# A change to a kernel

A Trainium2 kernel in raw Bass. Each change is traced through the code before it is run; then its result is given, and at the end why.

## The inputs

From the reference program:

~~~python
D_MODEL = 1024
BATCH = 1
SEQ = 1024
DEPTH = 1
DEC_BATCH = 8
DEC_SEQ = 1
PAST_LEN = 2048
PAGE_SIZE = 128
MLA_HEADS = 8
MLA_Q_RANK = 256
MLA_KV_RANK = 128
MLA_NOPE_DIM = 64
MLA_ROPE_DIM = 32
MLA_V_DIM = 64
MLA_LATENT = MLA_KV_RANK + MLA_ROPE_DIM
DIL_PATTERNS = ((128, 1), (512, 4), (2048, 16))
DIL_GROUP_HEADS = 4
DIL_HEADS = DIL_GROUP_HEADS * len(DIL_PATTERNS)
DIL_HEAD_DIM = 64
D_FF = 2816
ROPE_THETA = 10000.0
RMS_EPS = 1e-6
Q_BLOCK = 128
N_BRANCHES = 2
IN_SPLITS = (MLA_Q_RANK, MLA_KV_RANK, MLA_ROPE_DIM,
             DIL_HEADS * DIL_HEAD_DIM, DIL_HEADS * DIL_HEAD_DIM, DIL_HEADS * DIL_HEAD_DIM,
             N_BRANCHES * D_MODEL)
IN_COLS = sum(IN_SPLITS)
kernel_name = "mla_dilated_gated_macaron_step"
~~~

The reference program's inputs, by name, type and shape:

~~~text
x_prompt: float32 [1, 1024, 1024]
x_sample: float32 [8, 1, 1024]
cache_mla: float32 [1, 160, 128, 160]
cache_win0: float32 [1, 8, 128, 2, 4, 64]
cache_win1: float32 [1, 8, 512, 2, 4, 64]
cache_win2: float32 [1, 8, 2048, 2, 4, 64]
page_table: int32 [8, 16]
norm_ffn1: float32 [1, 1024]
ffn1_w_gate: float32 [1, 1024, 2816]
ffn1_w_up: float32 [1, 1024, 2816]
ffn1_w_down: float32 [1, 2816, 1024]
norm_mix: float32 [1, 1024]
w_in: float32 [1, 1024, 4768]
b_gate: float32 [1, 2048]
mla_q_norm: float32 [1, 256]
mla_kv_norm: float32 [1, 128]
mla_w_uq: float32 [1, 256, 768]
mla_w_uk: float32 [1, 128, 8, 64]
mla_w_uv: float32 [1, 128, 8, 64]
w_o_mla: float32 [1, 512, 1024]
w_o_dil: float32 [1, 256, 1024]
w_out: float32 [1, 1024, 1024]
norm_ffn2: float32 [1, 1024]
ffn2_w_gate: float32 [1, 1024, 2816]
ffn2_w_up: float32 [1, 1024, 2816]
ffn2_w_down: float32 [1, 2816, 1024]
norm_final: float32 [1024]
~~~

## The kernel

This version passes the check below. Parts that the changes do not touch are left out, as marked.

~~~python
from contextlib import ExitStack
import numpy as np
import concourse.bass as bass
from concourse import mybir
F32 = mybir.dt.float32
F32R = mybir.dt.float32r
BF16 = mybir.dt.bfloat16
U16 = mybir.dt.uint16
I32 = mybir.dt.int32
ALU = mybir.AluOpType
ACT = mybir.ActivationFunctionType
AX = mybir.AxisListType.X
P = 128
# ... lines 14 to 16 left out
NS = 8
TOK = SEQ + NS
PAST = 2048
# ... lines 20 to 28 left out
GH = 4
# ... lines 30 to 32 left out
MH = 8
NPG = PAST // P
LAT = 160
MSCALE = float(96 ** -0.5)
DSCALE = float(HD ** -0.5)
# ... lines 38 to 42 left out
U_MIX = U_GATE + 16
# ... lines 44 to 47 left out
RAW = 2
# ... lines 49 to 59 left out
NREC = 8
class Tally:
    def __init__(self, sem):
        self.sem, self.k = sem, 0
    def by(self, instruction):
        instruction.then_inc(self.sem, 1)
        self.k += 1
        return self.k
def build(nc, io):
    with ExitStack() as ctx:
        def sem(name):
            return ctx.enter_context(nc.semaphore(name))
        def sb(name, shape, dt=F32):
            return ctx.enter_context(nc.sbuf_tensor(name, shape, dt))
        rope_m = sb("rope_m", [P, TOK])
        gains = sb("gains", [P, N_GAIN])
        ident = sb("ident", [P, P])
# ... lines 77 to 83 stand in the diff
        bias_col = sb("bias_col", [P, 2])
        st_negm = sb("st_negm", [P, 8])
        st_max = sb("st_max", [P, 8])
        st_den = sb("st_den", [P, 8])
        st_rden = sb("st_rden", [P, 8])
        qs_all = sb("qs_all", [P, MH, NS])
        samp = sb("samp", [P, 4 * NG, NS])
        ckv_s = sb("ckv_s", [P, NS])
        kr_s = sb("kr_s", [32, NS])
        osd = sb("osd", [P, 2, NS])
        m32 = sb("m32", [P, 3, TW])
        base = (nc.sbuf_base + 31) // 32 * 32
        ARENA = 197856
        sb("arena", [P, (ARENA + 32) // 4])
        def at(offset, name, shape, dt=F32):
            n = 4
            for s in shape[1:]:
                n *= s
            assert offset % 32 == 0 and offset + n <= ARENA, (name, offset, n)
            return nc.alloc_sbuf_tensor_at(name, shape, dt, offset=base + offset)
# ... lines 104 to 140 left out
        v_pair = [at(24704, "v_pair0", [P, 8, P]), at(57472, "v_pair1", [P, 8, P])]
        probsT = [at(28800, "probsT0", [P, 2, 6, 256]), at(41088, "probsT1", [P, 2, 8, 256])]
        probs = [at(61568, "probs0", [P, 1024]), at(74304, "probs1", [P, 1024])]
# ... lines 144 to 169 stand in the diff
        u_d = at(73984, "u_d", [NS * GH, 3, NG * HD])
        n_d = at(76288, "n_d", [NS * GH, 16])
        qk_n = at(76352, "qk_n", [NS * GH, NG * HD])
# ... lines 173 to 194 left out
        ps = ctx.enter_context(nc.psum_tensor("ps", [P, 8, 512], F32))
# ... lines 196 to 262 left out
        dec_landed = sem("dec_landed")
        x_kept = sem("x_kept")
        x_back = sem("x_back")
# ... lines 266 to 279 stand in the diff
        dd_v = sem("dd_v")
        dd_act = sem("dd_act")
        dd_pool = sem("dd_pool")
# ... lines 283 to 320 left out
        def add_square(eng, V, q, t, m):
# ... lines 322 to 332 left out
            V.tensor_tensor(acc[:, tile(t)], other, sq[:, e % 4, 0:w], ALU.add).then_inc(acc_done, 1)
        def lower(eng, V, q, t, m):
            e = KD * t + m
            eng.wait_ge(u_hi_done, 24 * q + e + 1)
            V.tensor_tensor(u_lo[:, m, tile(t)], xn[:, e % 3, 0:TILES[t][1]], u_hi[:, m, tile(t)].bitcast(F32),
                            ALU.subtract).then_inc(u_ready, 1)
        def group_tile(g, n):
            s, per = STRIDE[g], SEQ // P // STRIDE[g]
            first = n // per + (n % per) * P * s
# ... lines 342 to 370 left out
        def filler(S):
            i, s = divmod(S, 16)
            j = None
            first = 4 if i == 0 else 0
            if i < 3 and first <= s < first + 10:
                j = 10 * (i + 1) + s - first
# ... lines 377 to 380 left out
                           4: (4 * i - 1, (6, 7))})
            k, kbs = pv.get(s, (None, ()))
            return j, k, kbs
# ... lines 384 to 389 stand in the diff
        V_SLOT = [U_V % RING, (U_V + 1) % RING, (U_V + 2) % RING, (U_V + 3) % RING]
        def by_sequence(z):
            return z.rearrange("p (b x) -> p b x", x=136)[:, :, 0:MH].rearrange("p b h -> p h b")
        DD_N, DD_T, DD_X, DD_P, DD_LAST = 8, 9, 10, 11, 12
        DD_PARTS = {DD_LAST: range(0, 3), DD_LAST + 2: range(3, 6), DD_LAST + 4: range(6, NS)}
# ... lines 395 to 399 left out
        def _(sp):
# ... lines 401 to 403 left out
            def shift_window(g, first, n):
# ... lines 405 to 443 left out
            for p in range(4):
# ... lines 445 to 449 left out
                with sp.Fori(0, NPG) as j:
                    for k in range(2):
                        page = sp.value_load(pages[0:1, bass.ds(2 * j + (2 * NPG * p + k), 1)], min_val=0,
# ... lines 453 to 470 left out
            sp.wait_ge(latn_read, NS)
            for b in range(NS):
                sp.dma_start(q_b[:, b], io["q_nat"][b:b + 1].to_broadcast([P, NG * 256])).then_inc(kvd_landed[b], 16)
# ... lines 474 to 524 left out
            first = U_MIX + RAW + KD
            with sp.Fori(0, N1) as i:
                for k in range(4):
                    sp.wait_ge(split_done, 4 * i + (first + k - RAW + 1))
# ... lines 529 to 533 left out
            with sp.Fori(0, n_loop) as i:
                for k in range(4):
                    sp.wait_ge(split_done, 4 * i + (first + k - RAW + 1))
# ... lines 537 to 548 left out
        def _(pool):
            def split_unit(n, s, landed, used, to=None):
# ... lines 551 to 554 left out
                nc.gpsimd.tensor_tensor(hi, raw[:, s % RAW], zero[:].to_broadcast([P, UW]),
                                        ALU.add).then_inc(w_hi_done, 1)
                pool.wait_ge(w_hi_done, n + 1)
                nc.gpsimd.tensor_tensor(lo, raw[:, s % RAW], hi.bitcast(F32), ALU.subtract).then_inc(split_done, 1)
            nc.gpsimd.memset(zero[:], 0.0).then_inc(cleared, 1)
# ... lines 560 to 593 left out
            assert U_GATE % RING == 0 and (U_V - 2) % RING == 0
            assert (U_PROJ + 2) % RING == 0 and U_MIX % RING == 0 and U_FFN2 % RING == 0
            for i in range(4):
# ... lines 597 to 599 left out
                nc.gpsimd.tensor_tensor(pw_hi[:], pw_raw[:], zero[:].to_broadcast([P, PW]),
                                        ALU.add).then_inc(pw_hi_done, 1)
                pool.wait_ge(pw_hi_done, i + 1)
                nc.gpsimd.tensor_tensor(pw_lo[:], pw_raw[:], pw_hi[:].bitcast(F32),
                                        ALU.subtract).then_inc(pw_split, 1)
            pool.wait_ge(pv_ready, 16)
# ... lines 606 to 616 stand in the diff
                if b >= 2:
                    pool.wait_ge(dd_v, b - 1)
                nc.gpsimd.tensor_tensor(qk_d[:, b % 2], kv_d[:, :, b, 0:256],
                                        q_b[:, b].rearrange("p (g c) -> p g c", g=NG), ALU.mult).then_inc(dd_pool, 1)
# ... lines 621 to 626 left out
        def _(pe):
            mm = nc.tensor.matmul
            def mm3(out, wh, wl, xh, xl, start, stop):
                a = mm(out, wh, xh, start=start, stop=False)
                mm(out, wh, xl, start=False, stop=False)
                return a, mm(out, wl, xh, start=False, stop=stop)
            def norm(q, t):
# ... lines 634 to 636 left out
                mm(ps[:, t, 0:TILES[t][1]], ones[:], acc[:, tile(t)], start=True, stop=True).then_inc(ss_ready, 1)
# ... lines 638 to 814 left out
            def scores(S):
# ... lines 816 to 823 left out
                for a in range(0, n + 1, 4):
                    w = min(4, n + 1 - a) * P
                    bank = 2 * (S % 2) + a // 4
# ... lines 827 to 880 left out
                    transposes(S - 1)
            values(14, (4, 5))
            transposes(N_MLA - 1)
# ... lines 884 to 901 stand in the diff
            pe.wait_ge(dec_landed, 32)
            pe.wait_ge(qs_kept, 10)
            for h in range(MH):
# ... lines 905 to 951 stand in the diff
                    pe.wait_ge(dd_v, N_DDS)
                    for g in range(NG):
                        last = nc.tensor.transpose(DD_S[g], s_d[:, g], ident[:])
                    dd.by(last)
                if s == DD_P:
                    pe.wait_ge(dd_v, N_DDP)
                    for g in range(NG):
                        last = nc.tensor.transpose(ps[:, 6, 256 + g * 32:256 + (g + 1) * 32], p_d[:, g],
                                                   ident[0:32, 0:32])
                    dd.by(last)
                if s in DD_PARTS:
                    pe.wait_ge(go_kept, s - 2)
                    pe.wait_ge(dd_v, N_DDP + 1)
                    first, end = GH * DD_PARTS[s][0], GH * (DD_PARTS[s][-1] + 1)
# ... lines 966 to 977 left out
            def gscores(s):
# ... lines 979 to 987 left out
                for j in (0, 2, 1, 3):
                    h = SLOT_HEAD[j]
                    rows = slice(64 * (h % 2), 64 * (h % 2) + 64)
# ... lines 991 to 993 left out
                for half in range(2):
                    out = ps[:, 2 * (s % 2) + half, :].rearrange("p (j c) -> p j c", j=2)[:, :, 0:w]
                    last = mm(out, identb[:], mask.unsqueeze(1).to_broadcast([P, 2, w]), start=False, stop=True,
                              skip_group_check=True)
# ... lines 998 to 1065 left out
            for m in range(KD):
# ... lines 1067 to 1069 left out
                for t in range(NT):
                    j = NT * m + t
                    bank = 2 * ((j + 2) % 3)
# ... lines 1073 to 1108 left out
        def _(act):
# ... lines 1110 to 1123 left out
            def upper(q, t, m):
                if q < 3:
                    e = KD * t + m
                    act.wait_ge(xn_done, 24 * q + e + 1)
                    A(u_hi[:, m, tile(t)], xn[:, e % 3, 0:TILES[t][1]], ACT.Copy).then_inc(u_hi_done, 1)
# ... lines 1129 to 1170 left out
            def hidden(f, c, par, p):
                for t in range(NT):
# ... lines 1173 to 1181 left out
                    A(h_hi[:, par, c, tile(t)], h32[:, b, 0:w], ACT.Copy).then_inc(h_hi_done, 1)
# ... lines 1183 to 1198 left out
            for t in range(NT):
                for c in range(2):
                    act.wait_ge(proj_ready, 2 * t + c + 1)
                    A(cq[:, c, tile(t)], ps[:, 3 * c + t, 0:TILES[t][1]], ACT.Copy).then_inc(act_read, 1)
            for c in range(2, N_CHUNK):
                if c == 3:
                    continue
                for t in range(NT):
                    w = TILES[t][1]
                    act.wait_ge(proj_ready, 3 * c + t + 1)
                    bank = 3 * (c % 2) + t
                    if c == 2:
                        A(ckv[:, tile(t)], ps[:, bank, 0:w], ACT.Copy).then_inc(act_read, 1)
# ... lines 1212 to 1243 left out
            for k in range(2):
                for t in range(NT):
# ... lines 1246 to 1249 left out
                    bank = t if k == 0 else (3, 0, 1)[t]
# ... lines 1251 to 1267 left out
            for k in range(2):
                A(cq_hi[:, k], cq[:, k], ACT.Copy).then_inc(c_hi_done, 1)
            A(ckv_hi[:], ckv[:], ACT.Copy).then_inc(c_hi_done, 1)
            act.wait_ge(c_ready, 2)
            def rope_rows(par, h, r):
                A(kT[par][h][r:r + 32], kr[64:96, 0:SEQ], ACT.Copy).then_inc(kT_rope, 1)
# ... lines 1274 to 1276 left out
            A(ckv_s[:], ckv[:, SEQ:TOK], ACT.Copy).then_inc(kT_rope, 1)
            A(kr_s[:], kr[64:96, SEQ:TOK], ACT.Copy).then_inc(kT_rope, 1)
            P0 = 3 * N_CHUNK
            A0 = n_act_read(15, 2)
            for i in range(4):
                for k in range(4):
# ... lines 1283 to 1287 left out
                    for t in range(NT):
                        w = TILES[t][1]
                        act.wait_ge(proj_ready, 12 * i + (P0 + 3 * k + t + 1))
                        A(stage[:, slot, tile(t)], ps[:, 3 * (k % 2) + t, 0:w], ACT.Sigmoid,
                          bias=bias_col[:, k % 2:k % 2 + 1]).then_inc(act_read, 1)
# ... lines 1293 to 1295 left out
            def projected(j):
# ... lines 1297 to 1299 left out
                bank = (7 if i > 0 else 6 + e if e < 2 else 6 if e == 8 else e - 2)
                act.wait_ge(pj_ready, j + 1)
                if e < 2:
                    A(kT[i % 2][0][0:64, 512 * e:512 * e + 512], ps[0:64, bank, :], ACT.Copy).then_inc(pj_act, 1)
                elif e < 8:
                    h, t = divmod(e - 2, NT)
                    A(qT[i % 2][h][0:64, tile(t)], ps[0:64, bank, 0:TILES[t][1]], ACT.Copy).then_inc(pj_act, 1)
# ... lines 1307 to 1309 left out
            def exponential(S):
# ... lines 1311 to 1315 left out
                A(probs[S % 2][:, 0:w], ps[:, 2 * (S % 2):2 * (S % 2) + 2, :].rearrange("p a c -> p (a c)")[:, 0:w],
                  ACT.Exp, bias=st_negm[:, S % 8:S % 8 + 1], scale=MSCALE,
                  accum_out=st_den[:, S % 8:S % 8 + 1]).then_inc(probs_done, 1)
            def copy_odd(S):
# ... lines 1320 to 1322 left out
                for gr in GROUP_OF[s]:
                    if gr % 2:
# ... lines 1325 to 1328 left out
                        A(probsT[k % 2][:, h, a:a + w, (n % 2) * P:(n % 2) * P + P],
                          ps[:, 5, 0:w * P].rearrange("p (k c) -> p k c", k=w), ACT.Copy).then_inc(pT_odd, 1)
# ... lines 1331 to 1359 left out
            act.wait_ge(pT_ready, 24 * 4)
            act.dma_start(wukT[:], io["wukT"]).then_inc(dec_landed, 16)
            act.dma_start(wuv[:], io["wuv"]).then_inc(dec_landed, 16)
# ... lines 1363 to 1388 stand in the diff
            def dsampled(s):
                if s == DD_X:
                    act.wait_ge(dd_v, N_DDX)
                    for g in range(NG):
                        dda.by(A(p_d[:, g], DD_S[g], ACT.Exp, bias=n_d[:, 5:6], scale=DSCALE,
                                 accum_out=n_d[:, 6 + g:7 + g]))
                    dda.by(A(n_d[:, 10:13], n_d[:, 0:3], ACT.Exp, bias=n_d[:, 5:6], scale=DSCALE,
                             accum_out=n_d[:, 9:10]))
            def gcopy_odd(s):
# ... lines 1398 to 1400 left out
                A(gprobsT[:, s % 2, 512:1024].rearrange("p (j c) -> p j c", j=2)[:, :, 0:w],
                  ps[:, 5, :].rearrange("p (j c) -> p j c", j=2)[:, :, 0:w], ACT.Copy).then_inc(gT_odd, 1)
            act.wait_ge(om_done, OM_ALL)
            for s in range(24):
# ... lines 1405 to 1408 left out
                for j in range(GH):
                    last = A(gprobs[:, s % 2, 256 * j:256 * j + w],
                             ps[:, 2 * (s % 2) + j // 2, 256 * (j % 2):256 * (j % 2) + w], ACT.Exp,
                             bias=rec[:, s % NREC, 256 + j:257 + j], scale=DSCALE,
                             accum_out=rec[:, s % NREC, 260 + j:261 + j])
# ... lines 1414 to 1418 left out
            A(wgt[:], wgt[:], ACT.Exp).then_inc(cb_act, 1)
            for k in range(4):
                half, c = divmod(k, 2)
                act.wait_ge(oa_ready, k + 1)
                A(od_hi[:, c, half * 512:half * 512 + 512], ps[:, 2 * c + half, :], ACT.Copy).then_inc(od_hi_done, 1)
            A(od_hi[:, :, SEQ:TOK], osd[:], ACT.Copy).then_inc(od_hi_done, 1)
            for j in range(NT * KD):
                m, t = divmod(j, NT)
                act.wait_ge(merged, j + 1)
                A(m_hi[:, m, tile(t)], m32[:, j % 3, 0:TILES[t][1]], ACT.Copy).then_inc(m_hi_done, 1)
# ... lines 1429 to 1432 left out
        def _(dve):
            V = nc.vector
            def reciprocal(q, t):
                dve.wait_ge(std_done, 3 * q + t + 1)
                V.reciprocal(rstd[:, tile(t)], rstd[:, tile(t)]).then_inc(r_done, 1)
            def normalize(q, t, m):
# ... lines 1439 to 1446 left out
                V.scalar_tensor_tensor(dst, x[:, m, tile(t)], gains[:, G_NORM[q] + m:G_NORM[q] + m + 1],
                                       rstd[:, tile(t)], ALU.mult, ALU.mult).then_inc(xn_done, 1)
# ... lines 1449 to 1475 left out
            def hidden(f, c, par, between=None):
                for t in range(NT):
# ... lines 1478 to 1483 left out
                    V.tensor_tensor(h32[:, b, 0:w], ps[:, 3 + t, 0:w], silu[:, b, 0:w], ALU.mult).then_inc(h_mul, 1)
# ... lines 1485 to 1487 left out
                    V.tensor_tensor(h_lo[:, par, c, tile(t)], h32[:, b, 0:w], h_hi[:, par, c, tile(t)].bitcast(F32),
                                    ALU.subtract).then_inc(h_ready, 1)
            def add_down_block(p, j, m, t):
                dve.wait_ge(down_ready, 24 * p + (j + 2))
                V.scalar_tensor_tensor(x[:, m, tile(t)], ps[:, 6 + j % 2, 0:TILES[t][1]], 0.5, x[:, m, tile(t)],
                                       ALU.mult, ALU.add).then_inc(down_evac, 1)
# ... lines 1494 to 1511 left out
            for c in range(3, N_CHUNK):
                for t in range(NT):
                    w = TILES[t][1]
                    bank = 3 * (c % 2) + t
# ... lines 1516 to 1577 left out
            for k in range(3):
                dve.wait_ge(c_hi_done, k + 1)
                src, hi, lo = ((cq[:, k], cq_hi[:, k], cq_lo[:, k]) if k < 2 else (ckv[:], ckv_hi[:], ckv_lo[:]))
                V.tensor_tensor(lo, src, hi.bitcast(F32), ALU.subtract).then_inc(c_ready, 1)
            def projected(j):
# ... lines 1583 to 1585 left out
                bank = (7 if i > 0 else 6 + e if e < 2 else 7 if e == 9 else e - 2)
                dve.wait_ge(pj_ready, j + 1)
                if e < 2:
                    V.tensor_copy(kT[i % 2][1][0:64, 512 * e:512 * e + 512], ps[64:128, bank, :]).then_inc(pj_dve, 1)
                elif e < 8:
                    h, t = divmod(e - 2, NT)
                    V.tensor_tensor(qT[i % 2][h][64:128, tile(t)], ps[64:128, bank, 0:TILES[t][1]],
                                    rope_m[64:128, tile(t)], ALU.mult).then_inc(pj_dve, 1)
                    if t == NT - 1:
                        dve.wait_ge(pj_act, pj_act_count(j))
                        dve.wait_ge(pj_dve, pj_dve_count(j))
                        V.tensor_copy(qs_all[:, 2 * i + h], qT[i % 2][h][:, SEQ:TOK]).then_inc(qs_kept, 1)
# ... lines 1598 to 1600 left out
            def row_max(S):
# ... lines 1602 to 1604 left out
                V.tensor_reduce(st_max[:, S % 8:S % 8 + 1],
                                ps[:, 2 * (S % 2):2 * (S % 2) + 2, :].rearrange("p a c -> p (a c)")[:, 0:w],
                                axis=AX, op=ALU.max).then_inc(max_done, 1)
# ... lines 1608 to 1610 left out
            def scale(S):
# ... lines 1612 to 1614 left out
                V.reciprocal(st_rden[:, S % 8:S % 8 + 1], st_den[:, S % 8:S % 8 + 1]).then_inc(rden_done, 1)
# ... lines 1616 to 1630 left out
            def om_lower(k):
# ... lines 1632 to 1634 left out
                V.tensor_tensor(om_lo[:, i, cols], ps[:, OM_BANK[k], 0:256],
                                om_hi[:, i, cols].bitcast(F32), ALU.subtract).then_inc(om_done, 1)
# ... lines 1637 to 1640 left out
            for S in range(N_MLA):
                if S < N_MLA - 1:
                    row_max(S + 1)
                scale(S)
# ... lines 1645 to 1648 left out
                    projected(j)
                if pv_ends(S) is not None:
                    om_lower(pv_ends(S))
            om_lower(14)
# ... lines 1653 to 1709 stand in the diff
            d = Tally(dd_v)
            def dsampled(s):
                if s < NS:
                    dve.wait_ge(dd_pool, s + 1)
                    d.by(V.tensor_reduce(s_d[:, :, s * GH:(s + 1) * GH],
                                         qk_d[:, s % 2].rearrange("p g (h e) -> p g h e", h=GH), axis=AX, op=ALU.add))
                if s == DD_N:
                    dve.wait_ge(qd_landed, 16 * 3)
                    n = d.by(V.tensor_tensor(qk_n[:], u_d[:, 0], u_d[:, 1], ALU.mult))
                    dve.wait_ge(dd_v, n)
                    d.by(V.tensor_reduce(n_d[:, 0:3], qk_n[:].rearrange("p (g e) -> p g e", g=NG), axis=AX,
                                         op=ALU.add))
                    assert d.k == N_DDS
# ... lines 1723 to 1754 left out
            def gmax(s):
# ... lines 1756 to 1760 left out
                V.tensor_reduce(st_max[:, 4 * (s % 2):4 * (s % 2) + 4],
                                ps[:, 2 * (s % 2):2 * (s % 2) + 2, :].rearrange("p a (j c) -> p (a j) c", j=2)[:, :, 0:w],
                                axis=AX, op=ALU.max).then_inc(gmax_done, 1)
# ... lines 1764 to 1841 left out
            def mlower(j):
                m, t = divmod(j, NT)
                dve.wait_ge(m_hi_done, j + 1)
                V.tensor_tensor(m_lo[:, m, tile(t)], m32[:, j % 3, 0:TILES[t][1]], m_hi[:, m, tile(t)].bitcast(F32),
                                ALU.subtract).then_inc(m_ready, 1)
            for j in range(NT * KD):
                m, t = divmod(j, NT)
                w = TILES[t][1]
                bank = 2 * ((j + 2) % 3)
# ... lines 1851 to 1864 left out
                V.tensor_tensor(m32[:, j % 3, 0:w], y_mla, gated[:, 0:w], ALU.add).then_inc(merged, 1)
# ... lines 1866 to 1938 left out
def bf16_bits(a):
    return (a.astype(np.float32).view(np.uint32) >> 16).astype(np.uint16)
def tables():
    pos = np.concatenate([np.arange(SEQ), np.full(NS, PAST)]).astype(np.float32)
    def angles(dim):
        half = dim // 2
        inv = np.power(np.float32(10000.0), -np.arange(half, dtype=np.float32) * np.float32(2.0) / np.float32(dim))
        a = (pos[None, :] * inv[:, None].astype(np.float32)).astype(np.float32)
        return np.cos(a), np.sin(a)
    c, s = angles(HD)
    rope_c = np.concatenate([c, c, c, c])
    rope_s = np.concatenate([-s, s, -s, s])
    c, s = angles(32)
    rope_m = np.concatenate([c, c, -s, s] * 2)
# ... lines 1953 to 1959 stand in the diff
            "ident": np.eye(P, dtype=f), "ones": np.ones((P, P), f),
            "identb": bf16_bits(np.eye(P))}
SCRATCH = {
    "q_T": (NG, 2, P, SEQ), "gates": (16, P, TOK), "x_mid": (P, KD * TOK), "rec": (NG, SEQ, 264), "q_nat": (NS, NG * 256),
# ... lines 1964 to 1969 left out
def kernel(**inputs):
    import concourse.bacc as bacc
    from concourse.bass_utils import run_bass_kernel_spmd
    w = {k: np.asarray(v) for k, v in inputs.items()}
# ... lines 1974 to 2002 left out
    rows = np.concatenate([out["ckv_T"], out["kr_T"]]).T
# ... lines 2004 to 2014 left out
~~~

## The check

Each version is built for the chip and then run in the instruction-level simulator with its race detector on. The run must end, and the outputs must be finite and agree with the reference within bounds. A version can fail by a data race, a semaphore race, a deadlock, NaN or inf, wrong values, a read of memory that it has not written, or a refusal by the build. The simulator fills memory that was never written with NaN and refuses most reads of bytes that still belong to an earlier tile.

## Change 1, to the kernel above

~~~diff
--- before.py
+++ after.py
@@ -77,7 +77,7 @@
         ones = sb("ones", [P, P])
         identb = sb("identb", [P, P], BF16)
         masks = sb("masks", [P, 3 * P], BF16)
-        seq_mask = sb("seq_mask", [NS * MH, NS])
+        seq_mask = sb("seq_mask", [P, 2, NS])
         eps = sb("eps", [P, 1])
         zero = sb("zero", [P, 1])
         pages = sb("pages", [1, NS * NPG], I32)
@@ -144,26 +144,22 @@
         om_hi = at(82560, "om_hi", [P, 4, TOK], F32R)
         om_lo = at(99072, "om_lo", [P, 4, TOK], F32R)
         latn = at(115616, "latn", [P, NS * NPG, LAT])
-        lt_hi = at(24576, "lt_hi", [P, 4, 512], F32R)
-        lt_lo = at(32768, "lt_lo", [P, 4, 512], F32R)
-        krm = at(40960, "krm", [96, 4, 512], F32R)
-        kr_nat = at(49152, "kr_nat", [P, 2, NPG, 96])
-        z_hi = at(61440, "z_hi", [P, NS * 136], F32R)
-        z_lo = at(65792, "z_lo", [P, NS * 136], F32R)
-        z_rope = at(70144, "z_rope", [96, NS * 136], F32R)
+        lt = at(24576, "lt", [P, 8, 512])
+        krT = at(40960, "krT", [P, 8, P])
+        dprobs = at(45056, "dprobs", [P, 2, PAST])
+        kr_nat = at(45056, "kr_nat", [P, NS, NPG * 32])
+        dprobsT = at(24576, "dprobsT", [P, 2, NPG, P])
+        qabs = at(61440, "qabs", [P, NS, 32])
+        q_rope = at(67264, "q_rope", [P, 4, NS, 32])
+        olat_n = at(63488, "olat_n", [P, 2, P])
+        olat = at(64512, "olat", [P, NS, 32])
+        s_new = at(65536, "s_new", [P, 2, NS])
+        s_newT = at(65600, "s_newT", [NS, 2, P])
+        ckv_nat = at(66624, "ckv_nat", [NS, P])
+        s_tmp = at(67136, "s_tmp", [P, 2, NS])
+        s_stat = at(67200, "s_stat", [P, 2, 8])
         wukT = at(74496, "wukT", [64, MH * P])
         wuv = at(78592, "wuv", [P, MH * 64])
-        qabs = at(80640, "qabs", [P, NS, MH])
-        q_rope = at(80896, "q_rope", [32, NS, MH])
-        s_tmp = at(81152, "s_tmp", [NS * MH, NS])
-        s_stat = at(81184, "s_stat", [NS * MH, 8])
-        s_new = at(81216, "s_new", [NS * MH, NS])
-        s_newT = at(81248, "s_newT", [NS, NS * MH])
-        ckv_nat = at(81504, "ckv_nat", [NS, P])
-        olat = at(82016, "olat", [P, NS, MH])
-        dprobs = at(24576, "dprobs", [NS * MH, PAST])
-        dprobsT = at(32768, "dprobsT", [P, NPG, NS * MH])
-        olatT = at(36864, "olatT", [MH, NS * P])
         kv_d = at(115616, "kv_d", [P, NG, NS, 512])
         q_b = at(164768, "q_b", [P, NS, NG * 256])
         qk_d = at(189344, "qk_d", [P, 2, NG, 256])
@@ -266,14 +262,17 @@
         latn_landed = [sem(f"latn_landed{s}") for s in range(NS // 2)]
         kr_packed = sem("kr_packed")
         lt_ready = sem("lt_ready")
-        lt_hi_done = sem("lt_hi_done")
-        lt_lo_done = sem("lt_lo_done")
-        lat_read = sem("lat_read")
+        lt_act = sem("lt_act")
+        lt_dve = sem("lt_dve")
         latn_read = sem("latn_read")
         q_zeroed = sem("q_zeroed")
+        dsc_ready = sem("dsc_ready")
+        dT_ready = sem("dT_ready")
+        dT_act = sem("dT_act")
+        dT_dve = sem("dT_dve")
         dm_pe = sem("dm_pe")
+        dm_act = sem("dm_act")
         dm_v = sem("dm_v")
-        dm_act = sem("dm_act")
         kvd_landed = [sem(f"kvd_landed{b}") for b in range(NS)]
         qd_landed = sem("qd_landed")
         dd_pe = sem("dd_pe")
@@ -384,6 +383,9 @@
         def pv_ends(S):
             _, k, kbs = filler(S)
             return k if k is not None and kbs[-1] == 2 * (k % 4) + 1 else None
+        DM_QABS, DM_SN, DM_NEG, DM_S_NEW, DM_RDEN, DM_NEW_T, DM_SCALED, DM_OLAT = 1, 3, (6, 12), (7, 15), (9, 17), (14, 18), 20, 21
+        DMP_QABS, DMP_SN, DMP_NEW_T, DMP_OLAT_T, DMP_OS = 1, 2, (3, 4), 5, 6
+        DMA_ROPE, DMA_EXP, DMA_OS = 4, (6, 8), (9, 10)
         def latent_slot(b):
             return (b + NS // 2) % NS
         GSTEPS = [(g, n) for g in range(NG) for n in range(8)]
@@ -606,11 +608,9 @@
             for b in range(NS):
                 if b % 2 == 0:
                     pool.wait_ge(latn_landed[b // 2], 16 * 2 * NPG)
-                if b >= 2:
-                    pool.wait_ge(lt_ready, 4 * (b - 1))
-                nc.gpsimd.tensor_tensor(kr_nat[:, b % 2].rearrange("p n (c f) -> p n c f", c=3),
-                                        latn[:, latent_slot(b) * NPG:(latent_slot(b) + 1) * NPG, P:LAT].unsqueeze(2).to_broadcast([P, NPG, 3, 32]),
-                                        zero[:].unsqueeze(2).unsqueeze(3).to_broadcast([P, NPG, 3, 32]), ALU.add
+                nc.gpsimd.tensor_tensor(kr_nat[:, b].rearrange("p (n f) -> p n f", f=32),
+                                        latn[:, latent_slot(b) * NPG:(latent_slot(b) + 1) * NPG, P:LAT],
+                                        zero[:].unsqueeze(2).to_broadcast([P, NPG, 32]), ALU.add
                                         ).then_inc(kr_packed, 1)
             for b in range(NS):
                 pool.wait_ge(kvd_landed[b], 64)
@@ -884,18 +884,78 @@
             values(15, range(8))
             dm = Tally(dm_pe)
             def latents_T(u):
-                b, k = divmod(u, 4)
-                if k == 0 and b % 2 == 0:
+                quad, q = divmod(u, 4)
+                r, k = divmod(quad, 4)
+                b = 4 * r + q
+                if k == 0 and q % 2 == 0:
                     pe.wait_ge(latn_landed[b // 2], 16 * 2 * NPG)
                 if k == 0:
                     pe.wait_ge(kr_packed, b + 1)
                 if u >= 2:
-                    pe.wait_ge(lt_lo_done, 2 * (u - 1))
+                    pe.wait_ge(lt_act, u - 1)
+                    pe.wait_ge(lt_dve, u - 1)
+                first = latent_slot(b) * NPG + 4 * k
                 for j in range(4):
-                    page = 4 * k + j
-                    nc.tensor.transpose(ps[:, 4 + u % 2, j * P:(j + 1) * P], latn[:, latent_slot(b) * NPG + page, 0:P], ident[:])
-                    last = nc.tensor.transpose(ps[0:96, 6 + u % 2, j * P:(j + 1) * P], kr_nat[:, b % 2, page], ident[:])
-                last.then_inc(lt_ready, 1)
+                    nc.tensor.transpose(ps[:, 4 + u % 2, j * P:(j + 1) * P], latn[:, first + j, 0:P], ident[:])
+                nc.tensor.transpose(ps[:, 6 + u % 2, 0:P], kr_nat[:, b, k * P:(k + 1) * P], ident[:]
+                                    ).then_inc(lt_ready, 1)
+            def decode_scores(quad):
+                r, k = divmod(quad, 4)
+                pe.wait_ge(lt_act, 4 * quad + 4)
+                pe.wait_ge(lt_dve, 4 * quad + 4)
+                if quad == 0:
+                    pe.wait_ge(dm_v, DM_QABS)
+                    pe.wait_ge(dm_act, DMA_ROPE)
+                if quad == 1:
+                    pe.wait_ge(dm_v, DM_SN)
+                if quad == 4:
+                    pe.wait_ge(dm_act, DMA_EXP[0])
+                for q in range(4):
+                    mm(ps[32 * q:32 * q + 32, k, :], qabs[:, 4 * r + q], lt[:, (4 * quad + q) % 8],
+                       start=True, stop=False, skip_group_check=True)
+                for i in range(4):
+                    for q in range(4):
+                        last = mm(ps[32 * q:32 * q + 32, k, i * P:(i + 1) * P], q_rope[:, i, 4 * r + q],
+                                  krT[:, (4 * quad + q) % 8], start=False, stop=i == 3, skip_group_check=True)
+                last.then_inc(dsc_ready, 1)
+            def decode_PT(r):
+                if r == 0:
+                    pe.wait_ge(lt_act, 32)
+                    pe.wait_ge(lt_dve, 32)
+                pe.wait_ge(dm_act, DMA_EXP[r])
+                for g in range(4):
+                    e = 4 * r + g
+                    if e >= 2:
+                        pe.wait_ge(dT_act if e % 2 else dT_dve, (e - 2) // 2 + 1)
+                    for j in range(4):
+                        last = nc.tensor.transpose(ps[:, 4 + e % 2, j * P:(j + 1) * P],
+                                                   dprobs[:, r, (4 * g + j) * P:(4 * g + j + 1) * P], ident[:])
+                    last.then_inc(dT_ready, 1)
+                pe.wait_ge(dm_v, DM_S_NEW[r])
+                if r == 1:
+                    pe.wait_ge(dm_v, DM_NEW_T[0])
+                last = nc.tensor.transpose(ps[0:NS, 7, r * P:(r + 1) * P], s_new[:, r], ident[:])
+                if r == 0:
+                    last = nc.tensor.transpose(ps[0:NS, 7, 2 * P:3 * P], ckv_s[:], ident[:])
+                dm.by(last)
+            def decode_values(r):
+                pe.wait_ge(dm_v, DM_NEW_T[r])
+                pe.wait_ge(dT_act, 2 * r + 2)
+                pe.wait_ge(dT_dve, 2 * r + 2)
+                if r == 1:
+                    pe.wait_ge(dm_act, DMA_EXP[1])
+                bank = (6, 0)[r]
+                for j in range(-1, NPG):
+                    for q in range(4):
+                        rows = slice(32 * q, 32 * q + 32)
+                        if j < 0:
+                            last = mm(ps[rows, bank, 0:P], s_newT[:, r, rows], ckv_nat[:], start=True, stop=False,
+                                      skip_group_check=True)
+                        else:
+                            last = mm(ps[rows, bank, 0:P], dprobsT[:, r, j, rows],
+                                      latn[:, latent_slot(4 * r + q) * NPG + j, 0:P], start=False, stop=j == NPG - 1,
+                                      skip_group_check=True)
+                last.then_inc(latn_read, NS // 2)
             pe.wait_ge(om_done, OM_MLA)
             latents_T(0)
             latents_T(1)
@@ -905,47 +965,35 @@
                 last = mm(ps[:, 0, h * NS:(h + 1) * NS], wukT[:, h * P:(h + 1) * P], qs_all[0:64, h],
                           start=True, stop=True)
             dm.by(last)
-            pe.wait_ge(dm_v, 4)
-            pe.wait_ge(dm_act, 4)
-            for u in range(4 * NS):
-                b, k = divmod(u, 4)
-                if u + 2 < 4 * NS:
-                    latents_T(u + 2)
-                pe.wait_ge(lt_lo_done, 2 * u + 2)
-                z = slice(b * P, (b + 1) * P)
-                out = ps[:, k, :]
-                mm(out, z_hi[:, z], lt_hi[:, u % 4], start=b == 0, stop=False)
-                mm(out, z_lo[:, z], lt_hi[:, u % 4], start=False, stop=False)
-                mm(out, z_hi[:, z], lt_lo[:, u % 4], start=False, stop=False)
-                mm(out, z_rope[:, z], krm[:, u % 4], start=False, stop=b == NS - 1).then_inc(lat_read, 1)
-            mm(ps[0:64, 4, 0:NS], qabs[:].rearrange("p b h -> p (b h)"), ckv_s[:], start=True, stop=False)
-            dm.by(mm(ps[0:64, 4, 0:NS], q_rope[:].rearrange("p b h -> p (b h)"), kr_s[:], start=False, stop=True))
-            pe.wait_ge(dm_v, 13)
-            for j in range(NPG):
-                last = nc.tensor.transpose(ps[:, 5 + j // 8, (j % 8) * 64:(j % 8 + 1) * 64],
-                                           dprobs[:, j * P:(j + 1) * P], ident[0:64, 0:64])
+            for u in range(2, 8):
+                latents_T(u)
+            pe.wait_ge(dm_v, DM_QABS)
+            pe.wait_ge(dm_act, DMA_ROPE)
+            for r in range(2):
+                mm(ps[:, 1, r * NS:(r + 1) * NS], qabs[:, 4 * r:4 * r + 4].rearrange("p b h -> p (b h)"), ckv_s[:],
+                   start=True, stop=False)
+                last = mm(ps[:, 1, r * NS:(r + 1) * NS],
+                          q_rope[0:32, 0, 4 * r:4 * r + 4].rearrange("p b h -> p (b h)"), kr_s[:], start=False, stop=True)
             dm.by(last)
-            nc.tensor.transpose(ps[0:NS, 7, 0:64], s_new[:], ident[0:64, 0:64])
-            dm.by(nc.tensor.transpose(ps[0:NS, 7, 64:64 + P], ckv_s[:], ident[:]))
-            pe.wait_ge(dm_v, 15)
-            pe.wait_ge(dm_act, 8)
-            for b in range(NS):
-                out = ps[0:MH, b // 4, (b % 4) * P:(b % 4 + 1) * P]
-                heads = slice(b * MH, (b + 1) * MH)
-                mm(out, s_newT[:, heads], ckv_nat[:], start=True, stop=False)
-                for j in range(NPG):
-                    last = mm(out, dprobsT[:, j, heads], latn[:, latent_slot(b) * NPG + j, 0:P], start=False, stop=j == NPG - 1)
-                last.then_inc(latn_read, 1)
-            pe.wait_ge(dm_v, 16)
-            for b in range(NS):
-                last = nc.tensor.transpose(ps[:, 2, b * MH:(b + 1) * MH], olatT[:, b * P:(b + 1) * P],
-                                           ident[0:MH, 0:MH])
+            for quad in range(8):
+                decode_scores(quad)
+                if quad < 6:
+                    for q in range(4):
+                        latents_T(4 * (quad + 2) + q)
+            decode_PT(0)
+            decode_values(0)
+            decode_PT(1)
+            decode_values(1)
+            pe.wait_ge(dm_v, DM_SCALED)
+            for r in range(2):
+                last = nc.tensor.transpose(ps[:, 1, r * P:(r + 1) * P], olat_n[:, r], ident[:])
             dm.by(last)
-            pe.wait_ge(dm_v, 17)
+            pe.wait_ge(dm_v, DM_OLAT)
             for h in range(MH):
                 last = mm(ps[(h % 2) * 64:(h % 2) * 64 + 64, 3 + h % 2, (h // 2) * NS:(h // 2 + 1) * NS],
                           wuv[:, h * 64:(h + 1) * 64], olat[:, :, h], start=True, stop=True)
             dm.by(last)
+            assert dm.k == DMP_OS
             dd = Tally(dd_pe)
             def dsampled(s):
                 if s == DD_T:
@@ -1363,26 +1411,40 @@
             keep_om(15)
             da = Tally(dm_act)
             act.wait_ge(om_done, OM_MLA)
-            A(z_rope[:], zero[0:96].to_broadcast([96, NS * 136]), ACT.Copy).then_inc(q_zeroed, 1)
             act.wait_ge(qs_kept, 10)
-            act.wait_ge(q_zeroed, 3)
-            for k in range(3):
-                da.by(A(by_sequence(z_rope[32 * k:32 * k + 32]), qs_all[64:96], ACT.Copy))
-            da.by(A(q_rope[:].rearrange("p b h -> p h b"), qs_all[64:96], ACT.Copy))
-            for u in range(4 * NS):
+            act.wait_ge(q_zeroed, 2)
+            for i in range(4):
+                da.by(A(q_rope[32 * i:32 * i + 32, i, :, 0:MH].rearrange("p b h -> p h b"), qs_all[64:96], ACT.Copy))
+            def latents_copy(u):
                 act.wait_ge(lt_ready, u + 1)
-                if u >= 4:
-                    act.wait_ge(lat_read, u - 3)
-                A(lt_hi[:, u % 4], ps[:, 4 + u % 2, :], ACT.Copy).then_inc(lt_hi_done, 1)
-                A(krm[:, u % 4], ps[0:96, 6 + u % 2, :], ACT.Copy).then_inc(lt_hi_done, 1)
-            act.wait_ge(dm_v, 9)
-            da.by(A(dprobs[:], ps[0:64, 0:4, :].rearrange("p a c -> p (a c)"), ACT.Exp,
-                    bias=s_stat[:, 3:4], scale=MSCALE, accum_out=s_stat[:, 4:5]))
-            da.by(A(s_stat[:, 5:6], s_stat[:, 0:1], ACT.Exp, bias=s_stat[:, 3:4], scale=MSCALE))
-            act.wait_ge(dm_pe, 3)
-            for k in range(2):
-                da.by(A(dprobsT[:, 8 * k:8 * k + 8], ps[:, 5 + k, :], ACT.Copy))
-            act.wait_ge(dm_pe, 6)
+                if u >= 8:
+                    act.wait_ge(dsc_ready, u // 4 - 1)
+                if u % 2:
+                    A(lt[:, u % 8], ps[:, 4 + u % 2, :], ACT.Copy).then_inc(lt_act, 1)
+                else:
+                    A(krT[:, u % 8], ps[:, 6 + u % 2, 0:P], ACT.Copy).then_inc(lt_act, 1)
+            def decode_exp(r):
+                act.wait_ge(dm_v, DM_NEG[r])
+                da.by(A(dprobs[:, r], ps[:, 0:4, :].rearrange("p a c -> p (a c)"), ACT.Exp,
+                        bias=s_stat[:, r, 3:4], scale=MSCALE, accum_out=s_stat[:, r, 4:5]))
+                n = da.by(A(s_stat[:, r, 5:6], s_stat[:, r, 0:1], ACT.Exp, bias=s_stat[:, r, 3:4], scale=MSCALE))
+                assert n == DMA_EXP[r]
+            def probs_copy(e):
+                r, g = divmod(e, 4)
+                act.wait_ge(dT_ready, e + 1)
+                A(dprobsT[:, r, 4 * g:4 * g + 4], ps[:, 4 + e % 2, :].rearrange("p (j c) -> p j c", j=4), ACT.Copy
+                  ).then_inc(dT_act, 1)
+            for u in range(20):
+                latents_copy(u)
+            decode_exp(0)
+            for u in range(20, 32):
+                latents_copy(u)
+            probs_copy(1)
+            probs_copy(3)
+            decode_exp(1)
+            probs_copy(5)
+            probs_copy(7)
+            act.wait_ge(dm_pe, DMP_OS)
             da.by(A(om_hi[0:64, :, SEQ:TOK], ps[0:64, 3, 0:32].rearrange("p (k b) -> p k b", k=4), ACT.Copy))
             da.by(A(om_hi[64:128, :, SEQ:TOK], ps[64:128, 4, 0:32].rearrange("p (k b) -> p k b", k=4), ACT.Copy))
             dda = Tally(dd_act)
@@ -1653,57 +1715,89 @@
             copy_even(N_MLA - 1)
             om_lower(15)
             dv = Tally(dm_v)
-            for z in (z_hi, z_lo):
-                V.tensor_tensor(z[:], zero[:].to_broadcast([P, NS * 136]), zero[:].to_broadcast([P, NS * 136]),
-                                ALU.add).then_inc(q_zeroed, 1)
+            V.tensor_tensor(qabs[:].rearrange("p b h -> p (b h)"), zero[:].to_broadcast([P, NS * 32]),
+                            zero[:].to_broadcast([P, NS * 32]), ALU.add).then_inc(q_zeroed, 1)
+            V.tensor_tensor(q_rope[:].rearrange("p i b h -> p (i b h)"), zero[:].to_broadcast([P, NS * P]),
+                            zero[:].to_broadcast([P, NS * P]), ALU.add).then_inc(q_zeroed, 1)
             V.tensor_copy(samp[64:96, 0:MH], qs_all[96:128]).then_inc(qs_kept, 1)
             dve.wait_ge(qs_kept, 9)
             V.tensor_tensor(qs_all[64:96], qs_all[64:96], samp[64:96, 0:MH], ALU.add).then_inc(qs_kept, 1)
-            dve.wait_ge(dm_pe, 1)
-            dve.wait_ge(q_zeroed, 3)
-            q = ps[:, 0, 0:64].rearrange("p (h b) -> p h b", h=MH)
-            n = dv.by(V.tensor_copy(by_sequence(z_hi[:]), q))
-            dv.by(V.tensor_copy(qabs[:].rearrange("p b h -> p h b"), q))
+            def latents_copy(u):
+                dve.wait_ge(lt_ready, u + 1)
+                if u >= 8:
+                    dve.wait_ge(dsc_ready, u // 4 - 1)
+                if u % 2:
+                    V.tensor_copy(krT[:, u % 8], ps[:, 6 + u % 2, 0:P]).then_inc(lt_dve, 1)
+                else:
+                    V.tensor_copy(lt[:, u % 8], ps[:, 4 + u % 2, :]).then_inc(lt_dve, 1)
+            def decode_max(r):
+                dve.wait_ge(dsc_ready, 4 * r + 4)
+                n = dv.by(V.tensor_reduce(s_stat[:, r, 1:2], ps[:, 0:4, :].rearrange("p a c -> p (a c)"), axis=AX,
+                                          op=ALU.max))
+                dve.wait_ge(dm_v, n)
+                n = dv.by(V.tensor_tensor(s_stat[:, r, 2:3], s_stat[:, r, 0:1], s_stat[:, r, 1:2], ALU.max))
+                dve.wait_ge(dm_v, n)
+                n = dv.by(V.tensor_scalar(s_stat[:, r, 3:4], s_stat[:, r, 2:3], -MSCALE, None, ALU.mult))
+                assert n == DM_NEG[r], n
+            def decode_den(r):
+                dve.wait_ge(dm_act, DMA_EXP[r])
+                n = dv.by(V.tensor_scalar(s_new[:, r], seq_mask[:, r], s_stat[:, r, 5:6], None, ALU.mult))
+                assert n == DM_S_NEW[r], n
+                n = dv.by(V.tensor_tensor(s_stat[:, r, 6:7], s_stat[:, r, 4:5], s_stat[:, r, 5:6], ALU.add))
+                dve.wait_ge(dm_v, n)
+                dv.by(V.reciprocal(s_stat[:, r, 7:8], s_stat[:, r, 6:7]))
+            def probs_copy(e):
+                r, g = divmod(e, 4)
+                dve.wait_ge(dT_ready, e + 1)
+                V.tensor_copy(dprobsT[:, r, 4 * g:4 * g + 4], ps[:, 4 + e % 2, :].rearrange("p (j c) -> p j c", j=4)
+                              ).then_inc(dT_dve, 1)
+            def new_kept(r):
+                dve.wait_ge(dm_pe, DMP_NEW_T[r])
+                n = dv.by(V.tensor_copy(s_newT[:, r], ps[0:NS, 7, r * P:(r + 1) * P]))
+                if r == 0:
+                    n = dv.by(V.tensor_copy(ckv_nat[:], ps[0:NS, 7, 2 * P:3 * P]))
+                assert n == DM_NEW_T[r], n
+            def olat_scale(r):
+                dve.wait_ge(latn_read, NS // 2 * (r + 1))
+                dve.wait_ge(dm_v, DM_RDEN[r])
+                dv.by(V.tensor_scalar(olat_n[:, r], ps[:, (6, 0)[r], 0:P], s_stat[:, r, 7:8], None, ALU.mult))
+            latents_copy(0)
+            latents_copy(1)
+            dve.wait_ge(dm_pe, DMP_QABS)
+            dve.wait_ge(q_zeroed, 2)
+            dv.by(V.tensor_copy(qabs[:, :, 0:MH].rearrange("p b h -> p h b"),
+                                ps[:, 0, 0:64].rearrange("p (h b) -> p h b", h=MH)))
+            for u in range(2, 8):
+                latents_copy(u)
+            dve.wait_ge(dm_pe, DMP_SN)
+            n = dv.by(V.tensor_tensor(s_tmp[:], ps[:, 1, 0:2 * NS].rearrange("p (r b) -> p r b", r=2), seq_mask[:],
+                                      ALU.mult))
             dve.wait_ge(dm_v, n)
-            dv.by(V.tensor_tensor(by_sequence(z_lo[:]), q, by_sequence(z_hi[:]).bitcast(F32), ALU.subtract))
-            dve.wait_ge(dm_act, 3)
-            zr = by_sequence(z_rope[64:96])
-            dv.by(V.tensor_tensor(zr, qs_all[64:96], zr.bitcast(F32), ALU.subtract))
-            for u in range(4 * NS):
-                dve.wait_ge(lt_hi_done, 2 * u + 2)
-                if u >= 4:
-                    dve.wait_ge(lat_read, u - 3)
-                V.tensor_tensor(lt_lo[:, u % 4], ps[:, 4 + u % 2, :], lt_hi[:, u % 4].bitcast(F32), ALU.subtract
-                                ).then_inc(lt_lo_done, 1)
-                V.tensor_tensor(krm[32:64, u % 4], ps[32:64, 6 + u % 2, :], krm[32:64, u % 4].bitcast(F32),
-                                ALU.subtract).then_inc(lt_lo_done, 1)
-            dve.wait_ge(dm_pe, 2)
-            dv.by(V.tensor_tensor(s_tmp[:], ps[0:64, 4, 0:NS], seq_mask[:], ALU.mult))
-            dve.wait_ge(dm_v, 5)
-            dv.by(V.tensor_reduce(s_stat[:, 0:1], s_tmp[:], axis=AX, op=ALU.add))
-            dve.wait_ge(lat_read, 4 * NS)
-            dv.by(V.tensor_reduce(s_stat[:, 1:2], ps[0:64, 0:4, :].rearrange("p a c -> p (a c)"), axis=AX,
-                                  op=ALU.max))
-            dve.wait_ge(dm_v, 7)
-            dv.by(V.tensor_tensor(s_stat[:, 2:3], s_stat[:, 0:1], s_stat[:, 1:2], ALU.max))
-            dve.wait_ge(dm_v, 8)
-            dv.by(V.tensor_scalar(s_stat[:, 3:4], s_stat[:, 2:3], -MSCALE, None, ALU.mult))
-            dve.wait_ge(dm_act, 6)
-            dv.by(V.tensor_tensor(s_stat[:, 6:7], s_stat[:, 4:5], s_stat[:, 5:6], ALU.add))
-            dve.wait_ge(dm_v, 10)
-            dv.by(V.reciprocal(s_stat[:, 7:8], s_stat[:, 6:7]))
-            dve.wait_ge(dm_v, 11)
-            dv.by(V.tensor_scalar(s_new[:], seq_mask[:], s_stat[:, 5:6], s_stat[:, 7:8], ALU.mult, ALU.mult))
-            dv.by(V.tensor_scalar(dprobs[:], dprobs[:], s_stat[:, 7:8], None, ALU.mult))
-            dve.wait_ge(dm_pe, 4)
-            dv.by(V.tensor_copy(s_newT[:], ps[0:NS, 7, 0:64]))
-            dv.by(V.tensor_copy(ckv_nat[:], ps[0:NS, 7, 64:64 + P]))
-            dve.wait_ge(latn_read, NS)
-            dv.by(V.tensor_copy(olatT[:], ps[0:MH, 0:2, :].rearrange("p a c -> p (a c)")))
-            dve.wait_ge(dm_pe, 5)
-            dv.by(V.tensor_copy(olat[:].rearrange("p b h -> p (b h)"), ps[:, 2, 0:64]))
+            n = dv.by(V.tensor_reduce(s_stat[:, :, 0], s_tmp[:], axis=AX, op=ALU.add))
+            assert n == DM_SN
+            dve.wait_ge(dm_v, n)
+            for u in range(8, 20):
+                latents_copy(u)
+            decode_max(0)
+            for u in range(20, 32):
+                latents_copy(u)
+                if u == 23:
+                    decode_den(0)
+            probs_copy(0)
+            decode_max(1)
+            probs_copy(2)
+            new_kept(0)
+            decode_den(1)
+            probs_copy(4)
+            probs_copy(6)
+            new_kept(1)
+            olat_scale(0)
+            olat_scale(1)
+            dve.wait_ge(dm_pe, DMP_OLAT_T)
+            n = dv.by(V.tensor_copy(olat[:].rearrange("p b h -> p (b h)"), ps[:, 1, 0:2 * P]))
+            assert n == DM_OLAT, n
             for k in range(2):
-                dve.wait_ge(dm_act, 9 + k)
+                dve.wait_ge(dm_act, DMA_OS[k])
                 r = slice(64 * k, 64 * k + 64)
                 V.tensor_tensor(om_lo[r, :, SEQ:TOK], ps[r, 3 + k, 0:32].rearrange("p (k b) -> p k b", k=4),
                                 om_hi[r, :, SEQ:TOK].bitcast(F32), ALU.subtract).then_inc(om_done, 1)
@@ -1953,7 +2047,8 @@
     i, j = np.arange(P)[:, None], np.arange(P)[None, :]
     seen = np.concatenate([j >= i, j <= i, (j <= i) & ((i - j) % 2 == 0)], axis=1)
     masks = np.where(seen, 0.0, -1e30)
-    seq_mask = (np.arange(NS * MH)[:, None] // MH == np.arange(NS)[None, :])
+    row, group = np.arange(P)[:, None, None], np.arange(2)[None, :, None]
+    seq_mask = (4 * group + row // 32 == np.arange(NS)[None, None, :]) & (row % 32 < MH)
     f = np.float32
     return {"rope_c": rope_c.astype(f), "rope_s": rope_s.astype(f), "rope_m": rope_m.astype(f),
             "masks": bf16_bits(masks), "seq_mask": seq_mask.astype(f),
~~~

### Trace

1. The hunks in order.
   - `seq_mask` becomes [P,2,NS].
   - The arena at 24576..71360 gets new tenants: `lt`, `krT`, `dprobs`, `kr_nat`, `dprobsT`, `qabs`, `q_rope`, `olat_n`, `olat`, `s_*` and `ckv_nat`. The split z and lt tensors go.
   - Semaphores: `lt_act`, `lt_dve`, `dsc_ready`, `dT_*` in; `lt_hi_done`, `lt_lo_done`, `lat_read` out.
   - Constants DM_*, DMP_*, DMA_* are added.
   - Pool packs `kr_nat` for 8 sequences with no reuse wait.
   - PE gets quads on banks 0-3, transposes on banks 4-7, and values in banks 6 and 0.
   - ACT and DVE share the copies.
   - The host `seq_mask` table changes.

2. Arena bytes.
   - `lt` 8·512·4=16384: 24576..40960. `krT` 4096: ..45056. `dprobs` and `kr_nat` both 16384: 45056..61440.
   - `qabs` ..62464; `olat_n` 63488..64512; `olat` ..65536; `s_new` ..65600; `s_newT` ..66624; `ckv_nat` ..67136; `s_tmp` ..67200; `s_stat` ..67264; `q_rope` ..71360. All stay below `wukT` at 74496, and all offsets divide by 32.
   - Deliberate overlays are `dprobs`/`kr_nat` and `dprobsT`/`lt`. The fixed tensors grow by only 32 bytes.

3. Can `dprobs[:,0]` overwrite live `kr_nat`? It covers 45056..53248, sequences 0-3. `decode_exp(0)` waits `dm_v` 6, and the DVE got there after `dsc_ready` 4. Quads 0-3 hold all transposes of sequences 0-3, each behind `kr_packed`, and PE matmuls complete in program order. Half 1 follows `dsc_ready` 8 likewise. The overlay holds.

4. Can Pool run too far ahead? All eight `kr_nat` slots are distinct, so the dropped `lt_ready` wait protected nothing now needed. The old tenants `probsT1` (41088..57472) and `v_pair1` (57472..61568) are behind `pool.wait_ge(pv_ready, 16)`. The operand shapes are [P,16,32] on both sides, and `zero` broadcasts to that.

5. `dprobsT` over `lt`. Group e occupies exactly the 2048 bytes of lt slot e. Slots 0-3 are last read by quad 6, slots 4-7 by quad 7. Both precede `decode_PT(0)`, whose `dT_ready` gates every copy, and PE waits `lt_act` and `lt_dve` 32 first. No reader is left.

6. Copy ring. Unit u is transposed into banks 4+u%2 and 6+u%2. ACT reads bank 5 (odd `lt`) and 6 (even `krT`); DVE reads 4 and 7. u=2 waits both counts ≥1, so unit 0 has left; u=31 waits 30. Slot reuse: u=8 waits `dsc_ready` 1 (quad 0 held unit 0); u=20 waits 4 (quad 3, unit 12); u=31 waits 6 (quad 5, unit 23). All are exact.

7. Tallies.
   - DVE: qabs 1, s_tmp 2, reduce 3; max(0) 4-6; den(0) 7,8,9; max(1) 10-12; new_kept(0) 13,14; den(1) 15,16,17; new_kept(1) 18; olat_scale 19,20; olat 21. This matches every DM constant.
   - PE: 1,2,3,4,5,6 match DMP. ACT: 4 rope, 6, 8, then 9, 10. Each semaphore has one incrementing engine.

8. Deadlock around quad 3? PE issues quad 3, then `latents_T(20)` wants 19 copies, u=21 wants 20, u=22 wants 21. DVE copies 0..19, then `decode_max(0)` waits `dsc_ready` 4, already issued by PE. ACT's exp(0) follows `dm_v` 6, then copy 20 proceeds. Quad 4 needs ACT 6, reached. DVE's den(0) after copy 23 needs the same. No circle.

9. Deadlock at the end? PE e=2 waits `dT_dve` 1 and e=3 waits `dT_act` 1, served by copies 0 and 1. DVE then runs max(1) (`dsc_ready` 8), copy 2, and new_kept(0) on `dm_pe` 3. That PE step needs `dm_v` 7, set long before. ACT takes copy 3, then exp(1) on `dm_v` 12. `decode_values(0)` needs 14 and two copies each, present. DVE den(1) needs ACT 8. PE's e=4..7 need `dT_dve` 2 and 3 and `dT_act` 2 and 3, then `dm_v` 15. `decode_values(1)` needs 18, which follows `dm_pe` 4. All advance.

10. PSUM reuse. Quad 0 overwrites bank 0 after DM_QABS. Quad 1 overwrites bank 1 after DM_SN. Quad 4 follows exp(0). Values use bank 6, last read by ACT at unit 30 (`lt_act` 32), and bank 0 after exp(1). The bank 7 second round waits 14. `olat` transposes into bank 1 after 20. `wuv` uses bank 4 after the `dT_dve` 4 wait.

11. Accumulation flags. In bank k, four `start=True` matmuls at partitions 0, 32, 64, 96 cover separate quadrants. By the Trainium skill's PSUM page, the zero region is bank × quadrants written, so none clears another. The rope matmuls then add on 128-column pieces whose bits are set. The value loop does likewise. Start partition 96 is among the 0/32/64/96 that the TensorE page allows.

12. Values. The transpose of `kr_nat` columns k·128.. gives partition 32i+f = page 4k+i. `q_rope[:, i]` is nonzero only in rows 32i..32i+31, so it selects page i. Score row 32q+h belongs to sequence 4r+q, and the mask table says the same. Columns 8..31 of `qabs` and `q_rope` are zeroed before use (`q_zeroed` 2), so padding rows score 0, with exp 1 and a positive denominator: finite. The new-token row uses the same masked exp. Normalising `olat_n` once by `s_stat[:, r, 7:8]` replaces the two earlier scalings. The transposed column r·128+32q+h equals b·32+h, matching `olat[:, :, h]`.

13. Is `last.then_inc(latn_read, NS // 2)` legal and sufficient? The Trainium skill's main page says compute semaphores increment by 1, and here the amount is 4. That could be a build refusal; the page does not say a larger amount is rejected, and the bass rules say "can increment by 1". Sum 4+4=8 satisfies `sp.wait_ge(latn_read, NS)`. Any omitted SP wait with threshold up to 4 means sequences 0-3 are read; above 4 it means all eight. It remains a risk.

14. Does a later load hit `olat_n`, `olat` or `s_stat` after `latn_read` 8? `q_b` starts at 164768, `kv_d` at 115616, `u_d` at 73984..76288: no overlap. `wukT` is read much earlier. Other dilated tenants at 61440..71360 and their gates are left out, so this cannot be closed fully.

15. Engine operands. The DVE `s_tmp` multiply has one PSUM and one SBUF input. `tensor_reduce` writes `s_stat[:, :, 0]`, [P,2] from [P,2,8]. Pool touches no PSUM. The new fp32 matmuls have N ≤ 512. The later reads of `s_stat` within DVE sit behind `dm_v` waits.

16. No printed line yields a fault. The riskiest new access is `dprobs` over `kr_nat`, closed by `dve.wait_ge(dsc_ready, 4 * r + 4)` and the `DM_NEG` wait. The increment by 4 and the unseen dilated tenants remain as residual doubt. The forecast is a pass.

Verdict before the run: it passes the check (chance of passing: 77 in 100).

### Result

The version passed the check. It also gave the right result on a Trainium2 chip.

## Why change 1 passed

A near version failed with a data race:

~~~text
PsumBankConflict: PSUM bank conflict (core 0): PE WRITE(ps) and the earlier PE WRITE(ps) both use PSUM bank 0, partitions 0-31, and nothing orders them: the earlier instruction is PE instruction #8444 and engine PE is only synchronized with PE instructions through #8425. PSUM collision: two Tensor Engine matmuls from different row tiles (stationary operands at SBUF partitions 0 and 32, tiling mode 32x32) write the same PSUM bank quadrant (partitions 0-31 and 0-31) without ordering. The PE array runs different row tiles of one tiling mode concurrently; on trn2 this is NRT error 1004 (PSUM_COLLISION) at 4 or more fp32 columns per matmul and silently wrong sums at 1-2 columns.
[cut]
~~~

From that version to this one (the hunks that bear on the fault; one other is left out):

~~~diff
--- before.py
+++ after.py
@@ -151,5 +151,5 @@
         dprobsT = at(24576, "dprobsT", [P, 2, NPG, P])
         qabs = at(61440, "qabs", [P, NS, 32])
-        q_rope = at(62464, "q_rope", [P, NS, 32])
+        q_rope = at(67264, "q_rope", [P, 4, NS, 32])
         olat_n = at(63488, "olat_n", [P, 2, P])
         olat = at(64512, "olat", [P, NS, 32])
@@ -916,7 +916,6 @@
                 for i in range(4):
                     for q in range(4):
-                        last = mm(ps[32 * q:32 * q + 32, k, i * P:(i + 1) * P], q_rope[32 * i:32 * i + 32, 4 * r + q],
-                                  krT[32 * i:32 * i + 32, (4 * quad + q) % 8], start=False, stop=i == 3,
-                                  skip_group_check=True)
+                        last = mm(ps[32 * q:32 * q + 32, k, i * P:(i + 1) * P], q_rope[:, i, 4 * r + q],
+                                  krT[:, (4 * quad + q) % 8], start=False, stop=i == 3, skip_group_check=True)
                 last.then_inc(dsc_ready, 1)
             def decode_PT(r):
@@ -1416,5 +1415,5 @@
             act.wait_ge(q_zeroed, 2)
             for i in range(4):
-                da.by(A(q_rope[32 * i:32 * i + 32, :, 0:MH].rearrange("p b h -> p h b"), qs_all[64:96], ACT.Copy))
+                da.by(A(q_rope[32 * i:32 * i + 32, i, :, 0:MH].rearrange("p b h -> p h b"), qs_all[64:96], ACT.Copy))
             def latents_copy(u):
                 act.wait_ge(lt_ready, u + 1)
@@ -1717,7 +1716,8 @@
             om_lower(15)
             dv = Tally(dm_v)
-            for z in (qabs, q_rope):
-                V.tensor_tensor(z[:].rearrange("p b h -> p (b h)"), zero[:].to_broadcast([P, NS * 32]),
-                                zero[:].to_broadcast([P, NS * 32]), ALU.add).then_inc(q_zeroed, 1)
+            V.tensor_tensor(qabs[:].rearrange("p b h -> p (b h)"), zero[:].to_broadcast([P, NS * 32]),
+                            zero[:].to_broadcast([P, NS * 32]), ALU.add).then_inc(q_zeroed, 1)
+            V.tensor_tensor(q_rope[:].rearrange("p i b h -> p (i b h)"), zero[:].to_broadcast([P, NS * P]),
+                            zero[:].to_broadcast([P, NS * P]), ALU.add).then_inc(q_zeroed, 1)
             V.tensor_copy(samp[64:96, 0:MH], qs_all[96:128]).then_inc(qs_kept, 1)
             dve.wait_ge(qs_kept, 9)
~~~

The fragile place is the rope part of `decode_scores`. Four pages' rope keys are stacked on partitions 32i..32i+31 of `krT`, and all four results go to bank k, in different 128-column pieces. The near version took `q_rope[32 * i:32 * i + 32, 4 * r + q]` against `krT[32 * i:32 * i + 32, ...]`. With q fixed, successive i are then different row tiles writing one bank and quadrant. The message names partitions 0 and 32, mode 32x32, bank 0, partitions 0-31: i=0 and i=1 at q=0, k=0 (quad 0 or 4; the message does not say which).

Here `q_rope[:, i, 4 * r + q]` and the whole `krT` slot contract over all 128 partitions, so these matmuls span the rows and no two row tiles exist. The sum stays right because `q_rope` is zeroed and ACT fills only `q_rope[32 * i:32 * i + 32, i, :, 0:MH]`, so the other three pages meet zeros. Four planes cost 4096 bytes, at 67264..71360.

The deciding rule is in the message, and the PSUM skill page agrees: different row tiles may not access one bank at the same time. Different q differ in column tile and quadrant, which may share a bank.

The trace in hindsight. Steps 3 to 12 carry the pass. The row-tile hazard was never asked about: step 11 treats `has_written` bits and output quadrants, and step 12 explains the zero-filled `q_rope[:, i]` only as page selection. Step 16 ranks `dprobs` over `kr_nat` as riskiest; the near run points to the rope matmuls.

Step 15 is false in "The later reads of `s_stat` within DVE sit behind `dm_v` waits": `decode_den` reads columns 4 and 5 behind `dve.wait_ge(dm_act, DMA_EXP[r])`.

The tallies, byte offsets and ring waits recount correctly. Steps 13 and 14 left doubts on left-out lines, and step 4 leans on `pv_ready`, whose increments are not printed. The result settles the increment of 4 as accepted and finds no clash with dilated tenants.

To carry over. When matmuls take their operands from 32-partition slices at different start partitions, check whether two of them write the same PSUM bank and quadrant, even in disjoint columns. A full 128-partition contraction with zeros in the unused rows avoids the row tiles.
